# A change to a kernel

A Trainium2 kernel in Tile. Each change is traced through the code before it is run; then its result is given, and at the end why.

## The inputs

From the reference program:

~~~python
D_MODEL = 2048
BATCH = 1
SEQ = 256
DEPTH = 1
ATTN_WIDTH = D_MODEL // 2
RWKV_WIDTH = D_MODEL - ATTN_WIDTH
ATTN_HEAD_DIM = 64
ATTN_HEADS = ATTN_WIDTH // (2 * ATTN_HEAD_DIM)
RWKV_HEAD_SIZE = 64
RWKV_HEADS = RWKV_WIDTH // RWKV_HEAD_SIZE
DECAY_LORA = 64
ICLR_LORA = 64
GATE_LORA = 160
D_FF = 5632
Q_BLOCK = 128
LN_EPS = 1e-5
ATTN_NORM_EPS = 1e-5
GN_EPS = 64e-5
ATTN_COLS = 3 * ATTN_WIDTH
RWKV_COLS = 3 * RWKV_WIDTH + DECAY_LORA + ICLR_LORA + GATE_LORA
IN_COLS = ATTN_COLS + RWKV_COLS
kernel_name = "hymba_diffattn_rwkv7_macaron_deepnorm"
~~~

The reference program's inputs, by name, type and shape:

~~~text
x: float32 [1, 256, 2048]
ffn1_w_gate: float32 [1, 2048, 5632]
ffn1_w_up: float32 [1, 2048, 5632]
ffn1_w_down: float32 [1, 5632, 2048]
ln1_g: float32 [1, 2048]
ln1_b: float32 [1, 2048]
w_in: float32 [1, 2048, 6432]
lambda_q1: float32 [1, 64]
lambda_k1: float32 [1, 64]
lambda_q2: float32 [1, 64]
lambda_k2: float32 [1, 64]
attn_norm_g: float32 [1, 128]
rwkv_mu: float32 [1, 3360]
rwkv_w0: float32 [1, 1024]
rwkv_w2: float32 [1, 64, 1024]
rwkv_a0: float32 [1, 1024]
rwkv_a2: float32 [1, 64, 1024]
rwkv_g2: float32 [1, 160, 1024]
rwkv_k_k: float32 [1, 1024]
rwkv_k_a: float32 [1, 1024]
rwkv_r_k: float32 [1, 16, 64]
rwkv_gn_g: float32 [1, 1024]
rwkv_gn_b: float32 [1, 1024]
w_out: float32 [1, 2048, 2048]
ln2_g: float32 [1, 2048]
ln2_b: float32 [1, 2048]
ffn2_w_gate: float32 [1, 2048, 5632]
ffn2_w_up: float32 [1, 2048, 5632]
ffn2_w_down: float32 [1, 5632, 2048]
ln3_g: float32 [1, 2048]
ln3_b: float32 [1, 2048]
~~~

## The kernel

This version passes the check below. Parts that the changes do not touch are left out, as marked.

~~~python
import math
from contextlib import ExitStack
import numpy as np
import concourse.bass as bass
import concourse.tile as tile
from concourse import mybir
from concourse.masks import make_identity
F32 = mybir.dt.float32
F32R = mybir.dt.float32r
AF = mybir.ActivationFunctionType
ALU = mybir.AluOpType
AX = mybir.AxisListType
P = 128
D = 2048
S = 256
DFF = 5632
NB = 512
AW = 1024
NH = 8
ALPHA = 2.0 ** 0.25
LN_EPS = 1e-5
ATTN_EPS = 1e-5
GN_EPS = 64e-5
LAMBDA_INIT = 0.8 - 0.6 * math.exp(-0.3 * 0)
LDEC = math.exp(-0.5)
SCALE = 64 ** -0.5
LAG = {"ffn": 4, "mix": 2}
NW = {"ffn": 7, "mix": 5}
NRAW = 3
BANKS = {"tr": ("at", 2), "sm": ("sm", 2), "pr": ("pr", 1), "at": ("at", 2)}
BG = 1.6
AT = 0.5
def build(tc, A, out):
    nc = tc.nc
    ctx = ExitStack()
    cp = ctx.enter_context(tc.tile_pool(name="cp", bufs=1))
    sp = ctx.enter_context(tc.tile_pool(name="sp", bufs=2))
    hp = ctx.enter_context(tc.tile_pool(name="hp", bufs=1))
    xp = ctx.enter_context(tc.tile_pool(name="xp", bufs=1))
    wp = ctx.enter_context(tc.tile_pool(name="wp", bufs=1))
    dp = ctx.enter_context(tc.tile_pool(name="dp", bufs=1, space=bass.MemoryType.DRAM))
    pa = ctx.enter_context(tc.tile_pool(name="pa", bufs=3, space=bass.MemoryType.PSUM))
    hp.tile([P, 4 * (S + 2)], F32, tag="H3", name="h3")
    HT = {"lw": "H0", "T1": "H1", "T2": "H2", "k": "H4"}
    uid = [0]
    def nm(s):
        uid[0] += 1
        return f"{s}_{uid[0]}"
    V, SC, G, T = nc.vector, nc.scalar, nc.gpsimd, nc.tensor
    ident = cp.tile([P, P], F32, tag="ident", name="ident")
    make_identity(nc, ident)
    neghalf = cp.tile([P, 1], F32, tag="neghalf", name="neghalf")
    V.memset(neghalf, -0.5)
    xs = [dp.tile([P, D], F32, tag=f"xs{t}", name=f"xs{t}") for t in range(2)]
    xT = {}
    tr_bank = []
    def transpose_split(src, tt, q, store, on_dve=False):
        tr = tr_bank[-1]()
        for j in range(4):
            T.transpose(tr[:, j, :], src[:, j * P:(j + 1) * P], ident)
        split(tr, store, tt, q, on_dve)
    def split(src, store, tt, q, on_dve=False):
        hi = xp.tile([P, 4, P], F32R, tag=f"xh{tt}{q}", name=nm("xh"))
        lo = xp.tile([P, 4, P], F32R, tag=f"xl{tt}{q}", name=nm("xl"))
        (V.tensor_copy if on_dve else SC.copy)(out=hi, in_=src)
        V.tensor_tensor(out=lo, in0=src, in1=hi.bitcast(F32), op=ALU.subtract)
        store[(tt, q)] = (hi, lo)
    def x_lhs(tt, k):
        hi, lo = xT[(tt, k // 4)]
        return hi[:, k % 4, :], lo[:, k % 4, :]
    class Stream:
        def __init__(self):
            self.pend = []
            self.acc = {}
            self.bg = []
            self.credit = {}
            self.hooks = {}
            self.step = 0
            self.slot = 0
        def phase(self, name, pool):
            assert not self.pend
            self.name, self.pool, self.slot = name, pool, 0
        def mm(self, st, tt):
            blk, ki, n, wh, wl = st
            if ki == 0:
                self.acc[tt] = pa.tile([P, NB], F32, tag="acc", name=nm("acc"))
            acc = self.acc[tt]
            ks, w = blk["ks"], blk["w"]
            last = len(ks) - 1
            for j in range(n):
                hi, lo = blk["lhs"](tt, ks[ki + j][1])
                a = acc[:, :w]
                T.matmul(a, hi, wh[:, j, :w], start=(ki + j == 0), stop=False)
                T.matmul(a, hi, wl[:, j, :w], start=False, stop=False)
                T.matmul(a, lo, wh[:, j, :w], start=False, stop=(ki + j == last))
            if ki + n > last:
                blk["done"](tt, acc)
        def block(self, src, c0, w, ks, lhs, done):
            blk = dict(ks=ks, w=w, lhs=lhs, done=done)
            for ki in range(0, len(ks), 2):
                for f in self.hooks.get(self.step, ()):
                    f()
                self.step += 1
                n = 2
                r0 = ks[ki][0]
                raw = wp.tile([P, n, NB], F32, tag="raw", name=nm("raw"), bufs=NRAW)
                pool = wp if self.slot < NW["mix"] else self.pool
                wh, wl = (pool.tile([P, n, NB], F32R, tag=f"{t}{self.slot}", name=nm(t)) for t in ("wh", "wl"))
                self.slot = (self.slot + 1) % NW[self.name]
                g = 1 if self.step == 1 else n
                for k in range(0, n, g):
                    c = slice(k, k + g)
                    nc.sync.dma_start(out=raw[:, c, :w], in_=src[(r0 + k) * P:(r0 + k + g) * P, c0:c0 + w].rearrange("(k p) n -> p k n", p=P))
                for k in range(0, n, g):
                    c = slice(k, k + g)
                    SC.copy(out=wh[:, c, :w], in_=raw[:, c, :w])
                    V.tensor_tensor(out=wl[:, c, :w], in0=raw[:, c, :w], in1=wh[:, c, :w].bitcast(F32), op=ALU.subtract)
                st = (blk, ki, n, wh, wl)
                self.mm(st, 0)
                self.pend.append(st)
                if len(self.pend) > max(0, min(LAG[self.name], self.step // 4 - 1)):
                    self.mm(self.pend.pop(0), 1)
                self.run_bg()
        def flush(self):
            while self.pend:
                self.mm(self.pend.pop(0), 1)
        def spawn(self, gen, rate):
            self.bg.append(gen)
            self.credit[gen] = [0.0, rate]
        def run_bg(self):
            for g in list(self.bg):
                c = self.credit[g]
                c[0] = min(c[0], 0.0) + c[1]
                while c[0] > 0 and g in self.bg:
                    try:
                        cost = next(g)
                    except StopIteration:
                        self.bg.remove(g)
                        break
                    if cost is None:
                        break
                    c[0] -= cost
        def advance(self, g):
            try:
                return next(g) is not None
            except StopIteration:
                self.bg.remove(g)
                return True
        def drain(self, gens):
            while any(g in self.bg for g in gens):
                if not any([self.advance(g) for g in gens if g in self.bg]):
                    assert any([self.advance(g) for g in self.bg if g not in gens])
    stream = Stream()
    KX = [(k, k) for k in range(16)]
    def ln_tail(tt, y, st, gt, bt, last):
        mv = sp.tile([P, 2], F32, tag="mv", name=nm("mv"))
        V.bn_aggr(out=mv, in_=st)
        ve = sp.tile([P, 1], F32, tag="ve", name=nm("ve"))
        V.tensor_scalar(out=ve, in0=mv[:, 1:2], scalar1=LN_EPS, scalar2=None, op0=ALU.add)
        rs = sp.tile([P, 1], F32, tag="rs", name=nm("rs"))
        G.tensor_tensor(out=rs, in0=ve, in1=neghalf, op=ALU.pow)
        for q in range(4):
            c = slice(q * NB, (q + 1) * NB)
            yq = y[q]
            V.scalar_tensor_tensor(out=yq, in0=yq, scalar=mv[:, 0:1], in1=gt[:, c], op0=ALU.subtract, op1=ALU.mult)
            V.scalar_tensor_tensor(out=yq, in0=yq, scalar=rs, in1=bt[:, c], op0=ALU.mult, op1=ALU.add)
            if last:
                nc.sync.dma_start(out=out[tt * P:(tt + 1) * P, c], in_=yq)
            else:
                transpose_split(yq, tt, q, xT)
                nc.scalar.dma_start(out=xs[tt][:, c], in_=yq)
    def load_gb(pool, g, b, tg, tb, after=None):
        gt = (hp if tg == "J1" else pool).tile([P, D], F32, tag=tg, name=nm("lng"))
        bt = pool.tile([P, D], F32, tag=tb, name=nm("lnb"))
        if after is not None:
            G.tensor_copy(out=gt[:, 0:1], in_=after)
            G.tensor_copy(out=bt[:, 0:1], in_=after)
        nc.gpsimd.dma_start(out=gt, in_=g.to_broadcast([P, D]))
        nc.gpsimd.dma_start(out=bt, in_=b.to_broadcast([P, D]))
        return gt, bt
    def ffn(fp, wg, wu, wd, lg, lb, res, last, extra=None):
        y = [fp.tile([P, D], F32, tag=f"y{t}", name=nm("y")) for t in range(2)]
        st = [sp.tile([P, 4, 6], F32, tag=f"st{t}", name=nm("st"), bufs=1) for t in range(2)]
        gb = []
        j0 = 0
        for half, nj in enumerate((6, 5)):
            hT = {}
            sg = {}
            def gate_done(tt, acc):
                s = fp.tile([P, NB], F32, tag="sg", name=nm("sg"), bufs=2)
                SC.activation(out=s, in_=acc, func=AF.Silu)
                sg[tt] = s
            def up_done(tt, acc, j):
                h = fp.tile([P, NB], F32, tag="h", name=nm("h"), bufs=2)
                V.scalar_tensor_tensor(out=h, in0=sg[tt], scalar=0.5, in1=acc, op0=ALU.mult, op1=ALU.mult)
                tr = tr_bank[-1]()
                for i in range(4):
                    T.transpose(tr[:, i, :], h[:, i * P:(i + 1) * P], ident)
                if j < 3:
                    if tt == 0:
                        hT[j] = hp.tile([P, 4, 4, P], F32R, tag=f"J{j}", name=nm("hh"))
                    hi, lo = hT[j][:, 2 * tt], hT[j][:, 2 * tt + 1]
                else:
                    n = 3 * tt + j - 3
                    o = 8 if n == 3 else 0
                    hl = hp.tile([P, o + 8 * P], F32R, tag=f"H{n}", name=nm("hh"))
                    hi, lo = [hl[:, o + c:o + c + NB].rearrange("p (a b) -> p a b", a=4) for c in (0, NB)]
                SC.copy(out=hi, in_=tr)
                V.tensor_tensor(out=lo, in0=tr, in1=hi.bitcast(F32), op=ALU.subtract)
                hT[(tt, j)] = (hi, lo)
            for j in range(nj):
                c0 = (j0 + j) * NB
                stream.block(wg, c0, NB, KX, x_lhs, gate_done)
                stream.block(wu, c0, NB, KX, x_lhs, lambda tt, acc, j=j: up_done(tt, acc, j))
            def h_lhs(tt, k, hT=hT):
                hi, lo = hT[(tt, k // 4)]
                return hi[:, k % 4, :], lo[:, k % 4, :]
            if half == 0 and extra is not None:
                extra(hT[(0, 0)][0][:, 0, 0:1].bitcast(F32))
            if half == 1:
                gb = load_gb(fp, lg, lb, "lng", "lnb", hT[(0, 0)][0][:, 0, 0:1].bitcast(F32))
            def down_done(tt, acc, n, half=half, hT=hT):
                c = slice(n * NB, (n + 1) * NB)
                if half == 0:
                    rc = fp.tile([P, NB], F32, tag="rc", name=nm("rc"), bufs=2)
                    G.tensor_copy(out=rc[:, 0:1], in_=hT[(0, 0)][0][:, 0, 0:1].bitcast(F32))
                    nc.scalar.dma_start(out=rc, in_=res[tt][:, c])
                    V.scalar_tensor_tensor(out=y[tt][:, c], in0=rc, scalar=ALPHA, in1=acc, op0=ALU.mult, op1=ALU.add)
                else:
                    V.tensor_tensor(out=y[tt][:, c], in0=y[tt][:, c], in1=acc, op=ALU.add)
                    V.bn_stats(out=st[tt][:, n, :], in_=y[tt][:, c])
                    if n == 3:
                        ln_tail(tt, [y[tt][:, i * NB:(i + 1) * NB] for i in range(4)], st[tt], gb[0], gb[1], last)
            for n in range(4):
                ks = [(j0 * 4 + k, k) for k in range(nj * 4)]
                stream.block(wd, n * NB, NB, ks, h_lhs, lambda tt, acc, n=n, f=down_done: f(tt, acc, n))
            j0 += nj
    def mixer_consts(fp, after):
        sc = sp.tile([P, 1], F32, tag="sc", name="sc", bufs=1)
        with tc.issue_after(G.tensor_copy(out=sc, in_=after).ins):
            return mixer_tables(fp)
    def mixer_tables(fp):
        c = {}
        vr = fp.tile([96, P], F32, tag="vr", name="vr")
        V.memset(vr, 0.0)
        def rows(r, ap):
            n = ap.shape[-1] // P
            nc.gpsimd.dma_start(out=vr[r:r + n, :], in_=ap.rearrange("(r c) -> r c", c=P))
        mu = A["rwkv_mu"][0]
        rows(0, mu[0:3072])
        for i, k in enumerate(("rwkv_w0", "rwkv_a0", "rwkv_k_k", "rwkv_k_a")):
            rows(24 + 8 * i, A[k][0])
        nc.gpsimd.dma_start(out=vr[56:64, :], in_=A["rwkv_r_k"][0].rearrange("(r e) n -> r (e n)", e=2))
        rows(64, A["rwkv_gn_g"][0])
        rows(72, A["rwkv_gn_b"][0])
        rows(80, mu[3072:3328])
        nc.gpsimd.dma_start(out=vr[82:83, 0:32], in_=mu[3328:3360].rearrange("(r c) -> r c", r=1))
        rows(83, A["attn_norm_g"][0])
        vt = tr_bank[-1]()
        T.transpose(vt[:, 0, :96], vr, ident[:96, :96])
        vB = cp.tile([P, 96], F32, tag="vB", name="vB")
        V.tensor_copy(out=vB, in_=vt[:, 0, :96])
        om = cp.tile([P, 83], F32, tag="om", name="om")
        V.tensor_scalar(out=om, in0=vB[:, 0:83], scalar1=-1.0, scalar2=1.0, op0=ALU.mult, op1=ALU.add)
        c["om"] = om
        ge = cp.tile([P, 1], F32, tag="ge", name="ge")
        V.memset(ge, GN_EPS)
        c["ge"] = ge
        ng = cp.tile([P, 1], F32, tag="ng", name="ng")
        V.tensor_scalar(out=ng, in0=vB[:, 83:84], scalar1=1.0 - LAMBDA_INIT, scalar2=None, op0=ALU.mult)
        for k in ("maskq", "bones", "dist", "smask"):
            a = A[k]
            c[k] = cp.tile(list(a.shape), F32, tag=k, name=k)
            nc.gpsimd.dma_start(out=c[k], in_=a)
        lq = fp.tile([P, 4, 64], F32, tag="lq", name="lq")
        for i, k in enumerate(("lambda_q1", "lambda_k1", "lambda_q2", "lambda_k2")):
            nc.gpsimd.dma_start(out=lq[:, i, :], in_=A[k].to_broadcast([P, 64]))
        lp = fp.tile([P, 2, 64], F32, tag="lp", name="lp")
        V.tensor_tensor(out=lp, in0=lq[:, 0:4:2, :], in1=lq[:, 1:4:2, :], op=ALU.mult)
        ls = cp.tile([P, 2], F32, tag="ls", name="ls")
        V.tensor_reduce(out=ls, in_=lp, axis=AX.X, op=ALU.add)
        c["ls"] = ls
        c["vB"], c["ng"] = vB, ng
        return c
    def mix(mp, pq, C):
        vB, om = C["vB"], C["om"]
        def bank(tag, shape=(P, NB)):
            return pq.tile(list(shape), F32, tag=BANKS[tag][0], name=nm(tag), bufs=BANKS[tag][1])
# ... lines 289 to 292 left out
        neglam = cp.tile([P, 1], F32, tag="neglam", name="neglam")
        le = cp.tile([P, 2], F32, tag="le", name="le")
        SC.activation(out=le, in_=C["ls"], func=AF.Exp)
        V.tensor_tensor(out=neglam, in0=le[:, 1:2], in1=le[:, 0:1], op=ALU.subtract)
        V.tensor_scalar(out=neglam, in0=neglam, scalar1=-LAMBDA_INIT, scalar2=None, op0=ALU.add)
        def chan_major(acc, tt, widths, dst):
            tot = sum(widths)
            tm = mp.tile([P, NB], F32, tag="tm", name=nm("tm"), bufs=2)
            SC.copy(out=tm[:, :tot], in_=acc[:, :tot])
            tr = bank("tr", (P, 4, P))
            o = 0
            for i, w in enumerate(widths):
                T.transpose(tr[:w, i, :], tm[:, o:o + w], ident)
                o += w
            dst(tr)
        def shift(praw, i, mi, dst, n=P):
            df = mp.tile([P, S], F32, tag="itmp", name=nm("df"))
            SC.activation(out=df[:n], in_=praw[:n, i, 0:S], func=AF.Copy, scale=vB[:n, mi:mi + 1])
            x1 = praw[:n, i, 1:S + 1]
            d = df[:n]
            if len(dst.shape) == 3:
                x1 = x1.rearrange("p (c t) -> p c t", c=4)
                d = d.rearrange("p (c t) -> p c t", c=4)
            V.scalar_tensor_tensor(out=dst, in0=x1, scalar=om[:n, mi:mi + 1], in1=d, op0=ALU.mult, op1=ALU.add)
        def lora_done(tt, acc):
            if tt == 0:
                pr = hp.tile([P, 4, S + 1], F32, tag="J1", name=nm("praw"))
                V.memset(pr[:, :, 0:1], 0.0)
                lora["raw"] = pr
            pr = lora["raw"]
            def dst(tr):
                c = slice(1 + tt * P, 1 + (tt + 1) * P)
                V.tensor_copy(out=pr[:, 0:2, c], in_=tr[:, 0:2, :])
                V.tensor_copy(out=pr[0:32, 2, c], in_=tr[0:32, 2, :])
            chan_major(acc, tt, [P, P, 32], dst)
            if tt == 1:
                tw = mp.tile([P, S], F32, tag="tw", name="tw")
                g1 = mp.tile([P, S], F32, tag="gs1", name="gs1")
                g2 = mp.tile([32, S], F32, tag="gs2", name="gs2")
# ... lines 332 to 340 left out
        qq = hp.tile([P, 2, 4, S], F32, tag="J2", name="qq")
        Qt = mp.tile([P, 16 * S], F32, tag="Q", name="Q")
        Q = Qt.rearrange("p (a c e t) -> p a c e t", a=4, c=4, e=2)
        class Group:
            def __init__(self, g):
                self.AR = (hp, mp)[g].tile([P, 4, 4, 2, 64], F32, tag=("J0", "ARd")[g], name=nm("AR"))
                self.BK = mp.tile([P, 4, 4, 3, 64], F32, tag=("BKc", "BKd")[g], name=nm("BK"))
                self.vp = mp.tile([P, 4, 64 + S], F32, tag=("vv", "vvd")[g], name=nm("vv"))
                self.vv = self.vp[:, :, 64:]
                V.memset(self.vp[:, :, 0:64], 0.0)
                self.al, self.rh = self.AR[:, :, :, 0, :], self.AR[:, :, :, 1, :]
                self.be, self.ka, self.av = (self.BK[:, :, :, i, :] for i in range(3))
                self.tl = hp.tile([P, 4, S], F32, tag=HT["T2"], name=nm("tl")) if g == 0 else mp.tile([P, 4, S], F32, tag="tl", name=nm("tl"))
                self.cum = hp.tile([P, 4, S], F32, tag=HT["T1"], name=nm("cum")) if g == 0 else qq[:, 1]
        def rwkv_start(g, prev=None):
            gr = Group(g)
            st = {"prev": prev, "group": gr}
            if prev is not None:
                prev["next"] = st
            st["gen"] = rwkv_group(g, st)
            stream.spawn(st["gen"], BG)
            return st
        def rwkv_cols(g, st):
            gr = st["group"]
            def done(tt, acc, i):
                if tt == 0:
                    pr = hp.tile([P, 4, S + 1], F32, tag="J1" if g == 0 and i == 2 else "H3", name=nm("praw"))
                    V.memset(pr[:, :, 0:1], 0.0)
                    st["raw"] = pr
                pr = st["raw"]
                chan_major(acc, tt, [P] * 4, lambda tr: SC.copy(out=pr[:, :, 1 + tt * P:1 + (tt + 1) * P], in_=tr))
                if tt == 1:
                    for p in range(4):
                        d = (gr.rh[:, p], gr.ka[:, p], gr.vv[:, p, :])[i]
                        shift(pr, p, 8 * i + 4 * g + p, d)
                    st["rkv"[i]] = True
                    if i == 2:
                        st["gen2"] = rwkv_values(g, st)
                        stream.spawn(st["gen2"], BG)
            for i in (1, 0, 2):
                stream.block(w_in, R0 + i * AW + g * NB, NB, KX, x_lhs, lambda tt, acc, i=i: done(tt, acc, i))
        def col(i, g, p):
            k = 24 + 8 * i + 4 * g + p
            return vB[:, k:k + 1]
        def v4(t):
            return t.rearrange("p a (c t) -> p a c t", c=4)
        def t4(tag):
            return hp.tile([P, 4, S], F32, tag=HT[tag], name=nm(tag))
        def merge(x):
            return x.rearrange("p a c t -> p (a c) t")
        def rwkv_values(g, st):
# ... lines 392 to 395 left out
            SV = hp.tile([P, 4, 4, 2, 64], F32, tag="J1", name=nm("SV"))
# ... lines 397 to 416 left out
        def rwkv_group(g, st):
# ... lines 418 to 468 left out
            PC = mp.tile([P, 4, 4], F32, tag="PC", name=nm("PC"), bufs=2)
# ... lines 470 to 493 left out
            dU = dp.tile([64, 32, 32], F32, tag="dU", name=nm("dU"))
            dY = dp.tile([64, 32, 32], F32, tag="dY", name=nm("dY"))
            dYT = dp.tile([32, 32, 32], F32, tag="dYT", name=nm("dYT"))
# ... lines 497 to 501 left out
            U = hp.tile([64, 32, 32], F32, tag=HT["T1"], name=nm("U"))
            nc.scalar.dma_start(out=U, in_=dU)
            Y = hp.tile([64, 32, 32], F32, tag=HT["T2"], name=nm("Y"))
# ... lines 505 to 507 left out
            for j in range(31, 0, -1):
                tmp = mp.tile([64, 256], F32, tag="Rs", name=nm("itmp"))
# ... lines 510 to 520 left out
            SV = st["SV"]
            TT = hp.tile([P, 16, 64], F32, tag=HT["lw"], name=nm("TT"))
# ... lines 523 to 525 left out
            YT = hp.tile([P, 16, 32], F32, tag=HT["T1"], name=nm("YT"))
            PT = hp.tile([P, 16, 32], F32, tag=HT["T2"], name=nm("PT"))
# ... lines 528 to 550 left out
            BT = [hp.tile([P, 8, 2, 64], F32, tag=HT[f"T{i + 1}"], name=nm("BT")) for i in range(2)]
# ... lines 552 to 563 left out
            for c in range(4):
# ... lines 565 to 569 left out
                Rs = mp.tile([P, 4, 64], F32, tag="Rs", name=nm("Rs"))
# ... lines 571 to 580 left out
                if c < 3:
# ... lines 582 to 585 left out
                    Sn = mp.tile([P, 4, 64], F32, tag="St", name=nm("St"), bufs=2)
# ... lines 587 to 613 left out
            gt = (hp, mp)[g].tile([P, 2, NB], F32, tag=("J0", "ARd")[g], name=nm("g2"))
# ... lines 615 to 646 left out
            o = (hp, mp)[g].tile([P, 4, S], F32, tag=("H3", "vvd")[g], name=nm("og"))
# ... lines 648 to 660 left out
        def attn_cols(g):
            st = {"q": qq[:, g],
                  "k": hp.tile([P, 4, S], F32, tag=HT["k"], name=nm("k"))}
            vj = hp.tile([P, 2, NB], F32, tag="H5", name=nm("v"))
            vt = [vj[:, t] for t in range(2)]
            st["v"] = vt
            def vdone(tt, acc):
                SC.copy(out=vt[tt], in_=acc)
            def qkdone(tt, acc, n):
                chan_major(acc, tt, [P] * 4, lambda tr: SC.copy(out=st[n][:, :, tt * P:(tt + 1) * P], in_=tr))
                if n == "q" and tt == 1:
                    st["left"] = 2
                    st["gens"] = [attn_heads(g, st, (i, i + 2)) for i in range(2)]
                    for x in st["gens"]:
                        stream.spawn(x, AT)
# ... lines 676 to 679 left out
        def attn_heads(g, st, heads):
            q, k, vt = st["q"], st["k"], st["v"]
            W = 3 * P
            spans = [slice(0, P), slice(P, W)]
            for h in heads:
                slope = 2.0 ** (-8.0 * (4 * g + h + 1) / NH)
                s = mp.tile([P, 2, W], F32, tag="s", name=nm("s"), bufs=2)
                mx = mp.tile([P, 2, 2], F32, tag="mx", name=nm("mx"), bufs=2)
                sm = mp.tile([P, 2, 2], F32, tag="ssum", name=nm("ssum"), bufs=2)
                rr = mp.tile([P, 2, 2], F32, tag="rr", name=nm("rr"), bufs=2)
# ... lines 690 to 707 left out
                for qb in range(2):
                    V.tensor_scalar(out=s[:, 0, spans[qb]], in0=s[:, 0, spans[qb]], scalar1=rr[:, qb, 0:1], scalar2=None, op0=ALU.mult)
                    V.scalar_tensor_tensor(out=s[:, 0, spans[qb]], in0=s[:, 1, spans[qb]], scalar=rr[:, qb, 1:2],
                                           in1=s[:, 0, spans[qb]], op0=ALU.mult, op1=ALU.add)
                yield 0.6
                tr = bank("at", (P, 4, P))
                for b in range(3):
                    T.transpose(tr[:, b, :], s[:, 0, b * P:(b + 1) * P], ident)
                pT = mp.tile([P, 3, P], F32, tag="pT", name=nm("pT"))
                SC.copy(out=pT, in_=tr[:, 0:3, :])
                yield 0.6
                po = bank("at", (P, 2, P))
                hc = slice(h * P, (h + 1) * P)
                T.matmul(po[:, 0, :], pT[:, 0, :], vt[0][:, hc], start=True, stop=True)
                T.matmul(po[:, 1, :], pT[:, 1, :], vt[0][:, hc], start=True, stop=False)
                T.matmul(po[:, 1, :], pT[:, 2, :], vt[1][:, hc], start=False, stop=True)
                ot = mp.tile([P, 2, P], F32, tag="ot", name=nm("ot"), bufs=2)
                ss = mp.tile([P, 2, 2], F32, tag="ss", name=nm("ss"), bufs=2)
                vr = mp.tile([P, 2, 2], F32, tag="vr", name=nm("vr"), bufs=2)
                fl = mp.tile([P, 2, 2], F32, tag="fl", name=nm("fl"), bufs=2)
                rs = mp.tile([P, 2, 2], F32, tag="ars", name=nm("ars"), bufs=2)
                for qb in range(2):
                    SC.activation(out=ot[:, qb, :], in_=po[:, qb, :], func=AF.Square, scale=2.0 ** -70, accum_out=ss[:, 1, qb:qb + 1])
                V.tensor_scalar(out=ot, in0=po, scalar1=1e18, scalar2=-1e18, op0=ALU.min, op1=ALU.max)
                for qb in range(2):
                    SC.activation(out=ot[:, qb, :], in_=ot[:, qb, :], func=AF.Square, accum_out=ss[:, 0, qb:qb + 1])
                yield 0.6
                V.tensor_scalar(out=vr[:, 0], in0=ss[:, 0], scalar1=1.0 / P, scalar2=ATTN_EPS, op0=ALU.mult, op1=ALU.add)
                V.tensor_scalar(out=vr[:, 1], in0=ss[:, 1], scalar1=1.0 / P, scalar2=1e-30, op0=ALU.mult, op1=ALU.max)
                G.tensor_tensor(out=rs, in0=vr, in1=neghalf[:, :, None].to_broadcast([P, 2, 2]), op=ALU.pow)
                V.tensor_scalar(out=fl[:, 0], in0=vr[:, 0], scalar1=1e30, scalar2=None, op0=ALU.is_le)
                V.tensor_scalar(out=fl[:, 1], in0=ss[:, 1], scalar1=2.0 ** -12, scalar2=2.0 ** -70, op0=ALU.is_lt, op1=ALU.mult)
                V.scalar_tensor_tensor(out=fl[:, 1], in0=vr[:, 0], scalar=1e30, in1=fl[:, 1], op0=ALU.is_gt, op1=ALU.mult)
                V.tensor_tensor(out=rs, in0=rs, in1=fl, op=ALU.mult)
                V.tensor_tensor(out=rs[:, 0], in0=rs[:, 0], in1=rs[:, 1], op=ALU.add)
                for qb in range(2):
                    V.tensor_scalar(out=ot[:, qb, :], in0=po[:, qb, :], scalar1=rs[:, 0, qb:qb + 1], scalar2=None, op0=ALU.mult)
                yield 0.6
                tr = bank("at", (P, 4, P))
                for qb in range(2):
                    T.transpose(tr[:, qb, :], ot[:, qb, :], ident)
                V.tensor_scalar(out=q[:, h, :], in0=tr[:, 0:2, :].rearrange("p a b -> p (a b)"), scalar1=C["ng"], scalar2=None, op0=ALU.mult)
                yield 0.6
            st["left"] -= 1
            if st["left"] == 0:
                res[g] = q
        def gens(*sts):
            return [g for st in sts for g in [st.get("gen"), st.get("gen2")] + st.get("gens", []) if g is not None]
        r1 = rwkv_start(0)
        rwkv_cols(0, r1)
        r2 = rwkv_start(1, r1)
        a1 = attn_cols(0)
        rwkv_cols(1, r2)
        stream.drain(gens(a1))
        a2 = attn_cols(1)
        stream.flush()
        oT = {}
        def ready(q):
            stream.drain(gens((a1, a2, r1, r2)[q]))
            for tt in range(2):
                split(res[q][:, :, tt * P:(tt + 1) * P], oT, tt, q)
        def o_lhs(tt, k):
            hi, lo = oT[(tt, k // 4)]
            return hi[:, k % 4, :], lo[:, k % 4, :]
        st = [sp.tile([P, 4, 6], F32, tag=f"st{t}", name=nm("st"), bufs=1) for t in range(2)]
        gb = []
        parts = [(0, 2), (1,), (3,)]
        rot = [0]
        def mix_bank():
            rot[0] += 1
            return bank(("sm", "at")[rot[0] % 2], (P, 4, P))
        tr_bank.append(mix_bank)
        def o_done(tt, acc, n, i):
            c = slice(n * NB, (n + 1) * NB)
            if i == 0:
                rc = mp.tile([P, NB], F32, tag="tm", name=nm("rc"), bufs=2)
                nc.scalar.dma_start(out=rc, in_=xs[tt][:, c])
                V.scalar_tensor_tensor(out=y[tt][n], in0=rc, scalar=ALPHA, in1=acc, op0=ALU.mult, op1=ALU.add)
            else:
                V.tensor_tensor(out=y[tt][n], in0=y[tt][n], in1=acc, op=ALU.add)
            if i == len(parts) - 1:
                V.bn_stats(out=st[tt][:, n, :], in_=y[tt][n])
                if n == 3:
                    ln_tail(tt, y[tt], st[tt], gb[0], gb[1], False)
        for i, qs in enumerate(parts):
            for q in qs:
                ready(q)
            if i == 0:
                yt = [hp.tile([P, 4, NB], F32, tag="J0", name=nm("y")), mp.tile([P, 4, NB], F32, tag="BKc", name=nm("y"))]
                y = [[yt[n // 2][:, 2 * (n % 2) + t, :] for n in range(4)] for t in range(2)]
            if 3 in qs:
                gb.extend(load_gb(mp, A["ln2_g"], A["ln2_b"], "J1", "Q"))
            ks = [(4 * q + j, 4 * q + j) for q in qs for j in range(4)]
            for n in range(4):
                stream.block(A["w_out"][0], n * NB, NB, ks, o_lhs, lambda tt, acc, n=n, i=i: o_done(tt, acc, n, i))
    def ffn_bank(pool):
        return lambda: pool.tile([P, 4, P], F32, tag="tr", name=nm("tr"))
    with tc.tile_pool(name="fp1", bufs=1) as fp, tc.tile_pool(name="pt1", bufs=4, space=bass.MemoryType.PSUM) as pt:
        tr_bank.append(ffn_bank(pt))
        stream.phase("ffn", fp)
        xc = [fp.tile([P, D], F32, tag=f"y{tt}", name=nm("xc")) for tt in range(2)]
        def load_x(tt, q):
            c = slice(q * NB, (q + 1) * NB)
            nc.sync.dma_start(out=xc[tt][:, c], in_=A["x"][0, tt * P:(tt + 1) * P, c])
            transpose_split(xc[tt][:, c], tt, q, xT, tt == 0 and q < 2)
        for q in range(4):
            stream.hooks[2 * q] = [lambda q=q, t=t: load_x(t, q) for t in range(2)]
        xr = [A["x"][0, t * P:(t + 1) * P, :] for t in range(2)]
        C = {}
        ffn(fp, A["ffn1_w_gate"][0], A["ffn1_w_up"][0], A["ffn1_w_down"][0], A["ln1_g"], A["ln1_b"], xr, False,
            lambda after: C.update(mixer_consts(fp, after)))
        stream.flush()
    with tc.tile_pool(name="mp", bufs=1) as mp, tc.tile_pool(name="pq", bufs=1, space=bass.MemoryType.PSUM) as pq:
        stream.phase("mix", mp)
        mix(mp, pq, C)
        stream.flush()
    with tc.tile_pool(name="fp2", bufs=1) as fp, tc.tile_pool(name="pt2", bufs=4, space=bass.MemoryType.PSUM) as pt:
        tr_bank.append(ffn_bank(pt))
        stream.phase("ffn", fp)
        ffn(fp, A["ffn2_w_gate"][0], A["ffn2_w_up"][0], A["ffn2_w_down"][0], A["ln3_g"], A["ln3_b"], xs, True)
        stream.flush()
    ctx.close()
_INS = ["x", "ffn1_w_gate", "ffn1_w_up", "ffn1_w_down", "ln1_g", "ln1_b", "w_in", "lambda_q1", "lambda_k1",
        "lambda_q2", "lambda_k2", "attn_norm_g", "rwkv_mu", "rwkv_w0", "rwkv_w2", "rwkv_a0", "rwkv_a2", "rwkv_g2",
        "rwkv_k_k", "rwkv_k_a", "rwkv_r_k", "rwkv_gn_g", "rwkv_gn_b", "w_out", "ln2_g", "ln2_b",
        "ffn2_w_gate", "ffn2_w_up", "ffn2_w_down", "ln3_g", "ln3_b"]
def constants():
    i = np.arange(P)
    s, t = i[:, None] % 64, i[None, :] % 64
    maskq = np.where(i[None, :] < 64, s < t, s <= t).astype(np.float32)
    bones = (i[:, None] // 64 == i[None, :] // 64).astype(np.float32)
    m = np.concatenate([np.arange(P), np.arange(S) - P])
    dist = (i[:, None] - m[None, :]).astype(np.float32)
    dist = np.where(dist >= 0, dist, np.float32(1e36)).astype(np.float32)
    smask = np.broadcast_to((np.arange(S) % 64 != 0).astype(np.float32), (P, S))
    return {"maskq": maskq, "bones": bones, "dist": dist, "smask": np.ascontiguousarray(smask)}
def kernel(**inputs):
    import concourse.bacc as bacc
    from concourse.bass_utils import run_bass_kernel_spmd
    nc = bacc.Bacc("TRN2", target_bir_lowering=False, num_devices=1, dynamic_dma_scratch_size=2048)
    arrays, args = {}, {}
    data = {n: inputs[n] for n in _INS}
    data.update(constants())
    for n, a in data.items():
        a = np.ascontiguousarray(a)
        arrays[f"in_{n}_dram"] = a
        args[n] = nc.dram_tensor(f"in_{n}_dram", a.shape, mybir.dt.from_np(a.dtype), kind="ExternalInput").ap()
    out = nc.dram_tensor("out_0_dram", (1, S, D), F32, kind="ExternalOutput").ap()
    with tile.TileContext(nc, schedule_with_timeline_sim=True) as tc:
        build(tc, args, out[0])
    r = run_bass_kernel_spmd(nc, [arrays], core_ids=[0])
    return r.results[0]["out_0_dram"]
~~~

## The check

Each version is built for the chip and then run in the instruction-level simulator with its race detector on. The run must end, and the outputs must be finite and agree with the reference within bounds. A version can fail by a data race, a semaphore race, a deadlock, NaN or inf, wrong values, a read of memory that it has not written, or a refusal by the build. The simulator fills memory that was never written with NaN and refuses most reads of bytes that still belong to an earlier tile. Tile gives a tile its slot at its first write; tiles of one tag take their slots in the order in which the code first writes them, while other ready work may be reordered; a deadlock over slots is found when the kernel is built.

## Change 1, to the kernel above

~~~diff
--- before.py
+++ after.py
@@ -24,9 +24,11 @@
 LAMBDA_INIT = 0.8 - 0.6 * math.exp(-0.3 * 0)
 LDEC = math.exp(-0.5)
 SCALE = 64 ** -0.5
-LAG = {"ffn": 4, "mix": 2}
-NW = {"ffn": 7, "mix": 5}
-NRAW = 3
+LAG = {"ffn": 1, "mix": 2}
+NW = {"ffn": 4, "mix": 5}
+NRAW = {"ffn": 8, "mix": 3}
+WIDE = {"ffn": 3, "mix": 2}
+NACC = {"ffn": 6, "mix": 3}
 BANKS = {"tr": ("at", 2), "sm": ("sm", 2), "pr": ("pr", 1), "at": ("at", 2)}
 BG = 1.6
 AT = 0.5
@@ -37,9 +39,8 @@
     sp = ctx.enter_context(tc.tile_pool(name="sp", bufs=2))
     hp = ctx.enter_context(tc.tile_pool(name="hp", bufs=1))
     xp = ctx.enter_context(tc.tile_pool(name="xp", bufs=1))
-    wp = ctx.enter_context(tc.tile_pool(name="wp", bufs=1))
     dp = ctx.enter_context(tc.tile_pool(name="dp", bufs=1, space=bass.MemoryType.DRAM))
-    pa = ctx.enter_context(tc.tile_pool(name="pa", bufs=3, space=bass.MemoryType.PSUM))
+    pa = ctx.enter_context(tc.tile_pool(name="pa", bufs=1, space=bass.MemoryType.PSUM))
     hp.tile([P, 4 * (S + 2)], F32, tag="H3", name="h3")
     HT = {"lw": "H0", "T1": "H1", "T2": "H2", "k": "H4"}
     uid = [0]
@@ -77,50 +78,98 @@
             self.hooks = {}
             self.step = 0
             self.slot = 0
-        def phase(self, name, pool):
+        def phase(self, name, pool, banks=None):
             assert not self.pend
-            self.name, self.pool, self.slot = name, pool, 0
+            self.name, self.pool, self.banks, self.slot, self.rot = name, pool, banks, 0, 0
+            self.wide = WIDE[name]
+        def bank(self):
+            i = self.rot
+            self.rot = (self.rot + 1) % NACC[self.name]
+            return (pa if i < 3 else self.banks).tile([P, NB], F32, tag=f"acc{i}", name=nm("acc"))
+        def load(self, src, r0, n, c0, w=NB, g=None):
+            raw = self.pool.tile([P, self.wide, NB], F32, tag="raw", name=nm("raw"), bufs=NRAW[self.name])
+            for k in range(0, n, g or n):
+                m = g or n
+                nc.sync.dma_start(out=raw[:, k:k + m, :w], in_=src[(r0 + k) * P:(r0 + k + m) * P, c0:c0 + w].rearrange("(k p) n -> p k n", p=P))
+            return raw
+        def halves(self, raw, n, w=NB, g=None):
+            wh, wl = (self.pool.tile([P, self.wide, NB], F32R, tag=f"{t}{self.slot}", name=nm(t)) for t in ("wh", "wl"))
+            self.slot = (self.slot + 1) % NW[self.name]
+            for k in range(0, n, g or n):
+                c = slice(k, k + (g or n))
+                SC.copy(out=wh[:, c, :w], in_=raw[:, c, :w])
+                V.tensor_tensor(out=wl[:, c, :w], in0=raw[:, c, :w], in1=wh[:, c, :w].bitcast(F32), op=ALU.subtract)
+            return wh, wl
+        def product(self, acc, lhs, n, wh, wl, first, last, w=NB):
+            a = acc[:, :w]
+            for j in range(n):
+                hi, lo = lhs(j)
+                T.matmul(a, hi, wh[:, j, :w], start=first and j == 0, stop=False, skip_group_check=True)
+                T.matmul(a, hi, wl[:, j, :w], start=False, stop=False, skip_group_check=True)
+                T.matmul(a, lo, wh[:, j, :w], start=False, stop=last and j == n - 1, skip_group_check=True)
         def mm(self, st, tt):
             blk, ki, n, wh, wl = st
+            ks = blk["ks"]
             if ki == 0:
-                self.acc[tt] = pa.tile([P, NB], F32, tag="acc", name=nm("acc"))
-            acc = self.acc[tt]
-            ks, w = blk["ks"], blk["w"]
-            last = len(ks) - 1
-            for j in range(n):
-                hi, lo = blk["lhs"](tt, ks[ki + j][1])
-                a = acc[:, :w]
-                T.matmul(a, hi, wh[:, j, :w], start=(ki + j == 0), stop=False)
-                T.matmul(a, hi, wl[:, j, :w], start=False, stop=False)
-                T.matmul(a, lo, wh[:, j, :w], start=False, stop=(ki + j == last))
-            if ki + n > last:
-                blk["done"](tt, acc)
-        def block(self, src, c0, w, ks, lhs, done):
+                self.acc[tt] = self.bank()
+            last = ki + n == len(ks)
+            self.product(self.acc[tt], lambda j: blk["lhs"](tt, ks[ki + j][1]), n, wh, wl, ki == 0, last, blk["w"])
+            if last:
+                blk["done"](tt, self.acc[tt])
+        def block(self, src, c0, w, ks, lhs, done, wide=None):
             blk = dict(ks=ks, w=w, lhs=lhs, done=done)
-            for ki in range(0, len(ks), 2):
+            wide = wide or self.wide
+            ki = 0
+            while ki < len(ks):
+                left = len(ks) - ki
+                n = wide if left % wide == 0 or left > 2 * wide else min(2, left)
                 for f in self.hooks.get(self.step, ()):
                     f()
                 self.step += 1
-                n = 2
-                r0 = ks[ki][0]
-                raw = wp.tile([P, n, NB], F32, tag="raw", name=nm("raw"), bufs=NRAW)
-                pool = wp if self.slot < NW["mix"] else self.pool
-                wh, wl = (pool.tile([P, n, NB], F32R, tag=f"{t}{self.slot}", name=nm(t)) for t in ("wh", "wl"))
-                self.slot = (self.slot + 1) % NW[self.name]
-                g = 1 if self.step == 1 else n
-                for k in range(0, n, g):
-                    c = slice(k, k + g)
-                    nc.sync.dma_start(out=raw[:, c, :w], in_=src[(r0 + k) * P:(r0 + k + g) * P, c0:c0 + w].rearrange("(k p) n -> p k n", p=P))
-                for k in range(0, n, g):
-                    c = slice(k, k + g)
-                    SC.copy(out=wh[:, c, :w], in_=raw[:, c, :w])
-                    V.tensor_tensor(out=wl[:, c, :w], in0=raw[:, c, :w], in1=wh[:, c, :w].bitcast(F32), op=ALU.subtract)
-                st = (blk, ki, n, wh, wl)
+                g = 1 if self.step == 1 else None
+                raw = self.load(src, ks[ki][0], n, c0, w, g)
+                st = (blk, ki, n) + self.halves(raw, n, w, g)
                 self.mm(st, 0)
                 self.pend.append(st)
                 if len(self.pend) > max(0, min(LAG[self.name], self.step // 4 - 1)):
                     self.mm(self.pend.pop(0), 1)
                 self.run_bg()
+                ki += n
+        def two_blocks(self, srcs, c0, x, comb, done):
+            s0, s1 = srcs
+            a, z, u, w, v = (self.bank() for i in range(5))
+            A11, A12, A21, A22 = ((lambda j, t=t, k=k: x(t, k + j)) for t in range(2) for k in (0, 3))
+            r11 = self.load(s0, 0, 3, c0)
+            self.product(a, A11, 3, *self.halves(r11, 3), True, False)
+            r12 = self.load(s1, 0, 3, c0)
+            V.tensor_tensor(out=r11, in0=r12, in1=r11, op=ALU.subtract)
+            self.product(z, comb(0), 3, *self.halves(r11, 3), True, True)
+            SC.copy(out=u, in_=a)
+            r22 = self.load(s1, 3, 3, c0)
+            V.tensor_tensor(out=r12, in0=r22, in1=r12, op=ALU.subtract)
+            V.tensor_tensor(out=r11, in0=r22, in1=r11, op=ALU.subtract)
+            self.product(u, comb(1), 3, *self.halves(r11, 3), False, False)
+            s5 = self.pool.tile([P, NB], F32, tag="s5", name=nm("s5"))
+            SC.copy(out=s5, in_=z)
+            SC.copy(out=w, in_=u)
+            r21 = self.load(s0, 3, 3, c0)
+            self.product(a, A12, 3, *self.halves(r21, 3), False, False)
+            V.tensor_tensor(out=u, in0=u, in1=s5, op=ALU.add)
+            self.product(w, comb(2), 3, *self.halves(r12, 3), False, False)
+            V.tensor_tensor(out=v, in0=w, in1=s5, op=ALU.add)
+            self.product(u, comb(3), 3, *self.halves(r22, 3), False, False)
+            V.tensor_tensor(out=r11, in0=r21, in1=r11, op=ALU.subtract)
+            rest = [(6, 3), (9, 3), (12, 2), (14, 2)]
+            for i, (src, banks) in enumerate(((s0, (a, w)), (s1, (u, v)))):
+                for k, n in rest:
+                    raw = self.load(src, k, n, c0)
+                    h = self.halves(raw, n)
+                    for t in range(2):
+                        if i == 0 and k == 6 and t == 1:
+                            self.product(w, A22, 3, *self.halves(r11, 3), False, False)
+                        self.product(banks[t], lambda j: x(t, k + j), n, *h, False, k == 14)
+                        if k == 14:
+                            done(i, t, banks[t])
         def flush(self):
             while self.pend:
                 self.mm(self.pend.pop(0), 1)
@@ -162,27 +211,48 @@
         for q in range(4):
             c = slice(q * NB, (q + 1) * NB)
             yq = y[q]
-            V.scalar_tensor_tensor(out=yq, in0=yq, scalar=mv[:, 0:1], in1=gt[:, c], op0=ALU.subtract, op1=ALU.mult)
-            V.scalar_tensor_tensor(out=yq, in0=yq, scalar=rs, in1=bt[:, c], op0=ALU.mult, op1=ALU.add)
+            V.scalar_tensor_tensor(out=yq, in0=yq, scalar=mv[:, 0:1], in1=gt[q], op0=ALU.subtract, op1=ALU.mult)
+            V.scalar_tensor_tensor(out=yq, in0=yq, scalar=rs, in1=bt[q], op0=ALU.mult, op1=ALU.add)
             if last:
                 nc.sync.dma_start(out=out[tt * P:(tt + 1) * P, c], in_=yq)
             else:
                 transpose_split(yq, tt, q, xT)
                 nc.scalar.dma_start(out=xs[tt][:, c], in_=yq)
-    def load_gb(pool, g, b, tg, tb, after=None):
-        gt = (hp if tg == "J1" else pool).tile([P, D], F32, tag=tg, name=nm("lng"))
+    def load_gb(pool, g, b, tg, tb):
+        gt = hp.tile([P, D], F32, tag=tg, name=nm("lng"))
         bt = pool.tile([P, D], F32, tag=tb, name=nm("lnb"))
-        if after is not None:
-            G.tensor_copy(out=gt[:, 0:1], in_=after)
-            G.tensor_copy(out=bt[:, 0:1], in_=after)
         nc.gpsimd.dma_start(out=gt, in_=g.to_broadcast([P, D]))
         nc.gpsimd.dma_start(out=bt, in_=b.to_broadcast([P, D]))
-        return gt, bt
+        return [[t[:, q * NB:(q + 1) * NB] for q in range(4)] for t in (gt, bt)]
+    def load_gb_over_x(g, b):
+        gb = [[], []]
+        for q in range(4):
+            for i, (t, a) in enumerate((("xh", g), ("xl", b))):
+                o = xp.tile([P, NB], F32, tag=f"{t}1{q}", name=nm("lngb"))
+                nc.gpsimd.dma_start(out=o, in_=a[:, q * NB:(q + 1) * NB].to_broadcast([P, NB]))
+                gb[i].append(o)
+        return gb
     def ffn(fp, wg, wu, wd, lg, lb, res, last, extra=None):
-        y = [fp.tile([P, D], F32, tag=f"y{t}", name=nm("y")) for t in range(2)]
+        y = []
         st = [sp.tile([P, 4, 6], F32, tag=f"st{t}", name=nm("st"), bufs=1) for t in range(2)]
         gb = []
         j0 = 0
+        def combinations():
+            raws = [fp.tile([P, 2, 6, P], F32, tag=f"y{i}", name=nm("xs")) for i in range(2)]
+            xr, sr = raws[0], raws[1].rearrange("p a b c -> p (a b) c").rearrange("p (s k) c -> p s k c", s=4)
+            for t in range(2):
+                for q, n in ((0, 4), (1, 2)):
+                    hi, lo = xT[(t, q)]
+                    V.tensor_tensor(out=xr[:, t, 4 * q:4 * q + n], in0=hi[:, :n].bitcast(F32), in1=lo[:, :n].bitcast(F32), op=ALU.add)
+            x11, x12, x21, x22 = (xr[:, t, 3 * i:3 * i + 3] for t in range(2) for i in range(2))
+            V.tensor_tensor(out=sr[:, 0], in0=x21, in1=x22, op=ALU.add)
+            V.tensor_tensor(out=sr[:, 1], in0=sr[:, 0], in1=x11, op=ALU.subtract)
+            V.tensor_tensor(out=sr[:, 2], in0=x11, in1=x21, op=ALU.subtract)
+            V.tensor_tensor(out=sr[:, 3], in0=x12, in1=sr[:, 1], op=ALU.subtract)
+            sh, sl = (fp.tile([P, 4, 3, P], F32R, tag=t, name=nm(t)) for t in ("xsh", "xsl"))
+            SC.copy(out=sh, in_=sr)
+            V.tensor_tensor(out=sl, in0=sr, in1=sh.bitcast(F32), op=ALU.subtract)
+            return lambda i: lambda j: (sh[:, i, j, :], sl[:, i, j, :])
         for half, nj in enumerate((6, 5)):
             hT = {}
             sg = {}
@@ -210,19 +280,26 @@
                 hT[(tt, j)] = (hi, lo)
             for j in range(nj):
                 c0 = (j0 + j) * NB
-                stream.block(wg, c0, NB, KX, x_lhs, gate_done)
-                stream.block(wu, c0, NB, KX, x_lhs, lambda tt, acc, j=j: up_done(tt, acc, j))
+                if j0 + j == 0:
+                    stream.block(wg, c0, NB, KX, x_lhs, gate_done, 2)
+                    comb = combinations()
+                    stream.block(wu, c0, NB, KX, x_lhs, lambda tt, acc, j=j: up_done(tt, acc, j))
+                    stream.flush()
+                else:
+                    stream.two_blocks((wg, wu), c0, x_lhs, comb, lambda i, tt, acc, j=j: up_done(tt, acc, j) if i else gate_done(tt, acc))
             def h_lhs(tt, k, hT=hT):
                 hi, lo = hT[(tt, k // 4)]
                 return hi[:, k % 4, :], lo[:, k % 4, :]
+            if half == 0:
+                y.extend(fp.tile([P, D], F32, tag=f"y{t}", name=nm("y")) for t in range(2))
             if half == 0 and extra is not None:
                 extra(hT[(0, 0)][0][:, 0, 0:1].bitcast(F32))
             if half == 1:
-                gb = load_gb(fp, lg, lb, "lng", "lnb", hT[(0, 0)][0][:, 0, 0:1].bitcast(F32))
+                gb = load_gb_over_x(lg, lb)
             def down_done(tt, acc, n, half=half, hT=hT):
                 c = slice(n * NB, (n + 1) * NB)
                 if half == 0:
-                    rc = fp.tile([P, NB], F32, tag="rc", name=nm("rc"), bufs=2)
+                    rc = fp.tile([P, NB], F32, tag="sg", name=nm("rc"), bufs=2)
                     G.tensor_copy(out=rc[:, 0:1], in_=hT[(0, 0)][0][:, 0, 0:1].bitcast(F32))
                     nc.scalar.dma_start(out=rc, in_=res[tt][:, c])
                     V.scalar_tensor_tensor(out=y[tt][:, c], in0=rc, scalar=ALPHA, in1=acc, op0=ALU.mult, op1=ALU.add)
@@ -801,10 +878,10 @@
             for n in range(4):
                 stream.block(A["w_out"][0], n * NB, NB, ks, o_lhs, lambda tt, acc, n=n, i=i: o_done(tt, acc, n, i))
     def ffn_bank(pool):
-        return lambda: pool.tile([P, 4, P], F32, tag="tr", name=nm("tr"))
-    with tc.tile_pool(name="fp1", bufs=1) as fp, tc.tile_pool(name="pt1", bufs=4, space=bass.MemoryType.PSUM) as pt:
+        return lambda: pool.tile([P, 4, P], F32, tag="tr", name=nm("tr"), bufs=2)
+    with tc.tile_pool(name="fp1", bufs=1, reuse_waits="tile") as fp, tc.tile_pool(name="pt1", bufs=1, space=bass.MemoryType.PSUM, reuse_waits="tile") as pt:
         tr_bank.append(ffn_bank(pt))
-        stream.phase("ffn", fp)
+        stream.phase("ffn", fp, pt)
         xc = [fp.tile([P, D], F32, tag=f"y{tt}", name=nm("xc")) for tt in range(2)]
         def load_x(tt, q):
             c = slice(q * NB, (q + 1) * NB)
@@ -817,13 +894,13 @@
         ffn(fp, A["ffn1_w_gate"][0], A["ffn1_w_up"][0], A["ffn1_w_down"][0], A["ln1_g"], A["ln1_b"], xr, False,
             lambda after: C.update(mixer_consts(fp, after)))
         stream.flush()
-    with tc.tile_pool(name="mp", bufs=1) as mp, tc.tile_pool(name="pq", bufs=1, space=bass.MemoryType.PSUM) as pq:
+    with tc.tile_pool(name="mp", bufs=1, reuse_waits="tile") as mp, tc.tile_pool(name="pq", bufs=1, space=bass.MemoryType.PSUM, reuse_waits="tile") as pq:
         stream.phase("mix", mp)
         mix(mp, pq, C)
         stream.flush()
-    with tc.tile_pool(name="fp2", bufs=1) as fp, tc.tile_pool(name="pt2", bufs=4, space=bass.MemoryType.PSUM) as pt:
+    with tc.tile_pool(name="fp2", bufs=1, reuse_waits="tile") as fp, tc.tile_pool(name="pt2", bufs=1, space=bass.MemoryType.PSUM, reuse_waits="tile") as pt:
         tr_bank.append(ffn_bank(pt))
-        stream.phase("ffn", fp)
+        stream.phase("ffn", fp, pt)
         ffn(fp, A["ffn2_w_gate"][0], A["ffn2_w_up"][0], A["ffn2_w_down"][0], A["ln3_g"], A["ln3_b"], xs, True)
         stream.flush()
     ctx.close()
~~~

### Trace

1. Hunks in order.
 - Constants: `LAG` ffn 4→1, `NW` ffn 7→4, `NRAW` per phase, new `WIDE`, `NACC`.
 - Pools: `wp` goes; `pa` gets bufs=1 with tags acc0..acc2. acc3..acc5 come from `self.banks`.
 - Stream: `bank`, `load`, `halves`, `product`; `mm` and `block` rewritten; new `two_blocks` with tags s5, raw, wh/wl.
 - `ln_tail` and `load_gb` index gamma and beta by quarter; `load_gb_over_x` uses tags xh1q, xl1q.
 - `ffn`: `combinations` (tags y0, y1, xsh, xsl), first pair by `block` plus `flush`, all other pairs by `two_blocks`; `rc` moves from tag "rc" to tag "sg".
 - Pools get `reuse_waits="tile"`; tr goes from 4 bufs to 2.

2. Is the seven-product algebra right? Take x blocks A11..A22 (tokens t, k tiles 0-2 and 3-5), B11, B21 from gate and B12, B22 from up. `sr` holds S1=A21+A22, S2=S1-A11, S3=A11-A21, S4=A12-S2.
 - a=A11·B11; r11=B12-B11=T1; z=S1·T1.
 - r12=B22-B12=T3; r11=B22-T1=T2; u=copy(a)+S2·T2. w copies u, then adds S3·T3; v=w+s5; u gets +s5 and +S4·B22.
 - r11=B21-T2, so A22·r11 subtracts A22·T4 from w; a adds A12·B21.
 These are C11, C12, C21, C22 as Winograd's form gives them, and the rest (k=6,9,12,14) covers tiles 6..15. The values are correct.

3. Does accumulating on engine-written PSUM work? `SC.copy(out=u, in_=a)` is followed by a matmul with `start=False`. The Trainium skill's PSUM page says ScalarE and VectorE writes leave the written-bits alone, and a matmul without the first flag adds only where the bit is set. The first pair uses acc0, acc1 (gate) and acc2, acc3 (up), all 512 columns wide. The first `two_blocks` has rot=4: a=acc4, z=acc5, u=acc0, w=acc1, v=acc2. The seeded banks u, w, v had full-width matmuls; a and z begin with start=True. The next call has rot=3: a=acc3, z=acc4, u=acc5, w=acc0, v=acc1; all have bits set. In the second ffn the same first trips precede the seeds, so narrow blocks of the mixer do not matter. `v = w + s5` reads one PSUM operand, as that page demands. No fault here.

4. Banks: pa 3, pt1 3 acc + 2 tr = 5, total 8. The mixer has at 2, sm 2, pr 1 plus 3 = 8. It fits exactly.

5. SBUF in the ffn, bytes per partition.
 - fp: raw 8·6144=49152; wh/wl 8·6144=49152; y 16384; xsh, xsl 12288; sg 4096; h 4096; s5 2048; vr 512; lq 1024; lp 512. Sum 139264.
 - xp 16·2048=32768. hp 3·8192 + 6·4096 + 32 = 49184. cp about 5024, sp about 416.
 - Total about 226656 against 229376-2048=227328, taking the scratch parameter as bytes per partition. This fits narrowly; the mixer's total cannot be formed because lines are left out.

6. Slots inside one `two_blocks`. Live raw tiles reach r11, r12, r22, r21: 4 of 8. Halves: in the k=6 trip h is open while r11's halves take another, 2 of 4 slots. It closes on `NRAW` 8 and `NW` 4.

7. What is in `pend` when `two_blocks` runs? The pops are in `block` and `flush` only; `two_blocks` contains neither. After j=0 of half 0 the code calls `stream.flush()`, so pend is empty for j=1..5. Steps so far: gate 8 (width 2), up 6 (3,3,3,3,2,2), so step=14.
 Down, half 0: 24 k tiles, 8 steps per block, four blocks. At its first step, step=15, 15//4-1=2, so the limit is min(1,2)=1. pend becomes 1, no pop; each later step appends then pops one. After n=3 the pend still holds one entry: the last step of down n=3 for tt=1, and its `done` has not been called. `j0 += nj` follows with no flush.

8. Half 1 has j0=6, so `j0 + j == 0` never holds and all five pairs go through `two_blocks`. The held entry is popped only by the second append, inside half 1's first down block. (The first step there appends, giving length 2 > 1, and pops at once.) So its matmuls and `down_done(1, acc, 3)` of half 0 come in the code after all of half 1's gate and up work.

9. Do the held matmuls alone lock? They read old wh/wl, the old acc bank and H5, all already written. Tile may move ready work ahead, so these matmuls can be scheduled early and free those slots. That part alone is not a proof of a lock.

10. `down_done` is different. It does `rc = fp.tile([P, NB], F32, tag="sg", ..., bufs=2)` and `G.tensor_copy(out=rc[:, 0:1], in_=hT[(0, 0)][0]...)` with half 0's hT bound by default. Its first write to tag sg comes after the ten sg tiles that `gate_done` writes in half 1, so it must wait for those to be written first. It also reads half 0's J0 tile, so that J0 slot (hp, bufs=1) is not released until this copy has run.

11. Follow half 1. j=0: sg t0, t1 are written, `up_done` writes h t0, t1 (2 bufs), transposes go to the two tr banks. `SC.copy(out=hi, in_=tr)` for j=0, tt=0 first-writes the new J0 tile: blocked on the old J0. Both tr banks stay held, since j=0's tt=1 also goes into J0. j=1: h t0, t1 take the freed... correction: h j=0 is freed once its transposes are done, so h j=1 takes both h slots, but its transposes find no tr bank. j=2: sg t0, t1 may be written, but h for j=2 finds no slot, so these sg tiles stay held. j=3's sg cannot be written, j=4's neither, and rc stands behind them.
 Cycle: new J0 waits for the rc copy; rc waits for sg of j=4; those wait for h, tr, and the new J0. Reordering ready work cannot break it, because no member is ready.

12. Had it been otherwise in the passing code? There `block` ran for half 1's pairs and popped the held entry in its first steps, and rc had its own tag. Both protections are removed by this change.

13. Remaining places. `load_gb_over_x` writes xh1q, xl1q after the last up pair; the x readers for tt=1 are all traced before, so release is possible. `y` tiles are taken after `combinations` has read its y0, y1 raws. In `ln_tail`, `gt[q]` matches both loaders' lists. What `reuse_waits` does is builder behaviour; no finding rests on it.

14. Weighing: algebra, written-bits, banks and space hold. The unflushed entry before half 1, together with rc on tag sg reading the old J0, closes a slot cycle on every schedule that keeps the tag order. The build is expected to find that cycle before any value is computed, in ffn1's second half. The forecast is a deadlock.

Verdict before the run: it deadlocks (chance of passing: 8 in 100).

### Result

The version deadlocked.

~~~text
DeadlockException: Deadlock detected!
Tile lngb_755_4386 (needed by I-4387, InstDMACopy from kernel.py::232) is waiting for a slot of tag 'xh10' of pool 'xp' (bufs=1); all of that tag's slots are held by xh_9_108.
Tile lngb_756_4388 (needed by I-4389, InstDMACopy from kernel.py::232) is waiting for a slot of tag 'xl10' of pool 'xp' (bufs=1); all of that tag's slots are held by xl_10_109.
Tile lngb_757_4390 (needed by I-4391, InstDMACopy from kernel.py::232) is waiting for a slot of tag 'xh11' of pool 'xp' (bufs=1); all of that tag's slots are held by xh_23_169.
Tile lngb_758_4392 (needed by I-4393, InstDMACopy from kernel.py::232) is waiting for a slot of tag 'xl11' of pool 'xp' (bufs=1); all of that tag's slots are held by xl_24_170.
Tile lngb_759_4394 (needed by I-4395, InstDMACopy from kernel.py::232) is waiting for a slot of tag 'xh12' of pool 'xp' (bufs=1); all of that tag's slots are held by xh_35_225.
Tile lngb_760_4396 (needed by I-4397, InstDMACopy from kernel.py::232) is waiting for a slot of tag 'xl12' of pool 'xp' (bufs=1); all of that tag's slots are held by xl_36_226.
Tile lngb_761_4398 (needed by I-4399, InstDMACopy from kernel.py::232) is waiting for a slot of tag 'xh13' of pool 'xp' (bufs=1); all of that tag's slots are held by xh_47_281.
Tile lngb_762_4400 (needed by I-4401, InstDMACopy from kernel.py::232) is waiting for a slot of tag 'xl13' of pool 'xp' (bufs=1); all of that tag's slots are held by xl_48_282.
Tile wh_551_3237 (needed by I-3239, InstTensorCopy from kernel.py::100) is waiting for a slot of tag 'wh0' of pool 'fp1' (bufs=1); all of that tag's slots are held by wh_539_3171.
Tile acc_533_3164 (needed by I-3175, InstMatmult from kernel.py::107) is waiting for a slot of tag 'acc0' of pool 'pa' (bufs=1); all of that tag's slots are held by acc_458_2701.
Tile hh_530_3146 (needed by I-3147, InstTensorCopy from kernel.py::278) is waiting for a slot of tag 'J0' of pool 'hp' (bufs=1); all of that tag's slots are held by hh_83_468.
[cut]
~~~

## Trying a fix

Steps 7, 8 and 10 found it: `hh_530` waits for J0, held by `hh_83`, which the late `rc` copy reads. `acc_533` waits for acc0, held by `acc_458`, the unflushed entry's bank; `xh10` and `wh0` queue behind. A repair must empty `pend` before `two_blocks`; the message is cut.

~~~diff
--- before.py
+++ after.py
@@ -137,4 +137,5 @@
                 ki += n
         def two_blocks(self, srcs, c0, x, comb, done):
+            self.flush()
             s0, s1 = srcs
             a, z, u, w, v = (self.bank() for i in range(5))
~~~

The flush puts `down_done(1, acc, 3)` of half 0 before the second half's first sg, J0 and acc0 tiles, in both ffn calls. `hT`, `n` and `f` are bound as defaults, so the late call uses the right tiles. Five banks, 4 of 8 raw tiles and 2 of 4 half slots then suffice. Left are the narrow space total, 226656 against 227328, left-out mixer lines and rounding of the seven-product form; passing is likely. Chance of passing: 84 in 100.

The patched version passed the check.

The run confirms that the flush lets the build finish; the patched version was not run on a chip. It cures the fault for the check and gives up only the held entry's place behind the second half's gate and up work. "A repair must empty `pend` before `two_blocks`" is too strong: a tag of its own for `rc` would likely break the cycle, but 4096 more bytes exceed 227328. The older `stream.flush()` is now redundant.

## Why change 1 failed

The rule is the check's own: tiles of one tag are first written in code order, and a slot stays held until its tile's last use. A callback emitted late therefore cannot overtake pairs emitted before it whose tiles share its tag, even when its matmuls are ready. Here those pairs need J0 and acc0, which stay held until that callback has run. Before the change every pair went through `block`, whose pops ran the callback early, and `rc` had its own tag.

On a chip. The build stops while the instructions are being ordered, so no program exists and nothing reaches a chip.

The trace in hindsight. Steps 7, 8 and 10 decided it.

Step 8 is false at "only by the second append": the first append of the second half's first down block pops the held entry, as its own bracket says, and its conclusion stands.

Step 9 is false where "free those slots" covers the accumulator: matmuls do not release it, since `down_done` still reads it. Rotation confirms which bank that is: half 0's eight down accumulators take 5, 0, 1, 2, 3, 4, 5, 0.

Step 11 is false at "h j=1 takes both h slots": rotation stands at 0 when j=1 begins, so its `a` needs the held acc0, and neither its gate nor its h can run. So "j=2: sg t0, t1 may be written" is false too: the first `sg` that cannot be written is j=1's, where the trace has j=3's. acc0 closes the cycle there; J0 alone would close it only at j=3, as traced.

Recounted and right: 14 steps before the down blocks, eight banks, 226656 bytes. The pass of the patched version supports the algebra and written-bits steps, in the simulator only, and its build supports the space step. Step 5's limit assumed how the scratch parameter counts.

To carry over. When a new loop body bypasses a lagged queue, check what the queue still holds on entry, and whether the delayed callback must wait for the new body, as by first writing a tag that the body also fills, while the body needs a slot that only the callback releases.
